# A change to a kernel

A Trainium2 kernel in raw Bass for eight cores. Each change is traced through the code before it is run; then its result is given, and at the end why.

## The inputs

From the reference program:

~~~python
D_MODEL = 1024
BATCH = 1
SEQ = 1024
DEPTH = 1
CHUNK = 64
MEM_LEN = 256
Q_BLOCK = 128
FOX_HEADS = 8
FOX_HEAD_DIM = 64
FOX_WIDTH = FOX_HEADS * FOX_HEAD_DIM
FORGET_BIAS = 2.0
SSM_GROUP = 16
SSM_WIDTH = 512
SSM_GROUPS = SSM_WIDTH // SSM_GROUP
SSM_STATE = 64
DT_MIN = 1e-3
DT_MAX = 1e-1
CA_HEADS = 8
CA_HEAD_DIM = 64
CA_WIDTH = CA_HEADS * CA_HEAD_DIM
CA_LEFT_CHUNKS = 8
CA_BAND = (CA_LEFT_CHUNKS + 1) * CHUNK
REL_MIN = -(CHUNK - 1)
REL_MAX = 4 * CHUNK
N_REL = REL_MAX - REL_MIN + 1
N_BRANCH = 3
XA_HEADS = 4
XA_HEAD_DIM = D_MODEL // XA_HEADS
D_FF = 2816
CONV_WIDTH = 3
DN_ALPHA = (2 * DEPTH) ** 0.25
DN_BETA = (8 * DEPTH) ** -0.25
LN_EPS = 1e-5
NEG_INF = -1e30
_SPLITS = (FOX_WIDTH, FOX_WIDTH, FOX_WIDTH, FOX_HEADS, SSM_WIDTH,
           CA_WIDTH, CA_WIDTH, CA_WIDTH, D_MODEL, D_MODEL, D_MODEL)
N_IN = sum(_SPLITS)
kernel_name = "hybrid_fox_s5_chunkattn_deepnorm"
~~~

The reference program's inputs, by name, type and shape, before any split over the cores:

~~~text
x: float32 [1, 1024, 1024]
mem: float32 [1, 256, 1024]
w_in: float32 [1, 1024, 6664]
b_in: float32 [1, 6664]
ssm_lambda_re: float32 [1, 32, 64]
ssm_lambda_im: float32 [1, 32, 64]
ssm_log_dt: float32 [1, 32]
ssm_b_re: float32 [1, 32, 64, 16]
ssm_b_im: float32 [1, 32, 64, 16]
ssm_c_re: float32 [1, 32, 16, 64]
ssm_c_im: float32 [1, 32, 16, 64]
ssm_d: float32 [1, 512]
ca_rel_bias: float32 [1, 8, 320]
w_fox_o: float32 [1, 512, 1024]
w_ssm_glu: float32 [1, 512, 2048]
w_ca_o: float32 [1, 512, 1024]
w_o: float32 [1, 1024, 1024]
xa_wq: float32 [1, 1024, 1024]
xa_wkv: float32 [1, 1024, 2048]
xa_wo: float32 [1, 1024, 1024]
ffn_w_up: float32 [1, 1024, 5632]
ffn_conv_w: float32 [1, 3, 2816]
ffn_conv_b: float32 [1, 2816]
ffn_w_down: float32 [1, 2816, 1024]
ln_g: float32 [1, 3, 1024]
ln_b: float32 [1, 3, 1024]
~~~

## The kernel

This version passes the check below. Parts that the changes do not touch are left out, as marked.

~~~python
from contextlib import ExitStack
import concourse.bass as bass
from concourse import mybir
F32 = mybir.dt.float32
F32R = mybir.dt.float32r
BF16 = mybir.dt.bfloat16
ALU = mybir.AluOpType
ACT = mybir.ActivationFunctionType
AXX = mybir.AxisListType.X
CORES = 8
P = 128
D = 1024
S = 1024
KD = D // P
# ... lines 15 to 17 left out
PAIRS = HEADS // 2
QN = S // CORES
HALO = 2
# ... lines 21 to 48 left out
STAGES = (("su", 2), ("fk", 2), ("fv", 2), ("ck", 2), ("cv", 2), ("fq", 2), ("cq", 2), ("gs", 4),
          ("glu", 4), ("gate", 8), ("foxo", 2), ("cao", 2), ("km", 4), ("wo", 4), ("vm", 3), ("xq", 4),
# ... lines 51 to 67 left out
                      for j in range(_count)]
PAIR0 = {}
for _m, (_name, _j, _) in enumerate(PAIR_LIST):
    PAIR0.setdefault(_name, _m)
PAIR_PIECE = {m: pcs for m, (_, _, pcs) in enumerate(PAIR_LIST)}
STAGE_PAIRS = {n: [m for m, (s, _, _) in enumerate(PAIR_LIST) if s == n] for n, _ in STAGES[5:]}
SLOT_END = {q // 2: m for m, pcs in PAIR_PIECE.items() for q in pcs}
def ring_place(q):
    return q % RING
UNSCALED = 2
EXTRA_HOMES = ((7, PAIR0["cao"]), (8, PAIR0["km"] - 1), (9, PAIR0["km"] - 1), (10, PAIR0["km"] - 1), (11, PAIR0["km"] - 1),
               (12, PAIR0["vl"]), (13, PAIR0["xo"]))
def homes():
    place, gate = {n: n % RAW_A for n in range(NA)}, {}
    free = [(-1, b) for b in range(7)] + sorted((m, b) for b, m in EXTRA_HOMES)
    for n in range(NA, N_SLOTS):
        gate[n], place[n] = free.pop(0)
        free = sorted(free + [(SLOT_END[n], place[n])])
    return place, gate
HOME, HOME_GATE = homes()
def pair_bank(m):
    name, j, _ = PAIR_LIST[m]
    if name == "vl":
        return 2
    if name in ("gs", "glu", "gate", "foxo", "cao"):
        return (2, 4, 5)[m % 3]
    if name in ("up", "down"):
        return 4 + (m - PAIR0["up"]) % 4
    return 4 + m % 2
PAIR_BANK = [pair_bank(m) for m in range(len(PAIR_LIST))]
PAIR_BEFORE = [max((k for k in range(m) if PAIR_BANK[k] == PAIR_BANK[m]), default=None)
               for m in range(len(PAIR_LIST))]
RAW_KB = (64.5, 72.5, 80.5, 96.5, 88.5, 104.5, 0, 8, 175.75, 189, 133.5, 141.5, 197, 16)
MEM_PAIRS = STAGE_PAIRS["km"] + STAGE_PAIRS["vm"] + STAGE_PAIRS["vl"]
MEM_SLOT = {m: PAIR_PIECE[m][0] // 2 for m in MEM_PAIRS}
MEM_SPLIT_STEP = PAIRS + 1
DOWN_PIECES = [q for m in STAGE_PAIRS["down"] for q in PAIR_PIECE[m]]
WD_RING, WD_AHEAD, WD_FROM = 8, 8, 16
piece_tiles = lambda d: 2 if d % 6 == 5 else 4
ACT_EMPTIES = ("fq", "cq", "gs", "gate", "km", "vm", "vl", "xq")
# ... lines 108 to 113 stand in the diff
BLOCKS += [(1, "u", 1, b) for b in range(NPB)]
OUTER = 7
FFM, FFT = 32, 256
OWN0, U1 = NPB, NPB + 4
SU_BLOCKS = len(BLOCKS)
for _s in range(2):
    BLOCKS += [(SLOT0["fk"] + _s, "fk", 2 * _s + f, c) for f in range(2) for c in range(2)]
for _s in range(2):
    BLOCKS += [(SLOT0["fv"] + _s, "fv", _s, b) for b in range(8)]
for _s in range(2):
    BLOCKS += [(SLOT0["ck"] + _s, "ck", 2 * _s + f, c) for f in range(2) for c in range(2)]
for _s in range(2):
    BLOCKS += [(SLOT0["cv"] + _s, "cv", _s, b) for b in range(6)]
FIRST = {}
for _j, (_s, _, _, _) in enumerate(BLOCKS):
    FIRST.setdefault(_s, _j)
N_BLOCKS = len(BLOCKS)
SPLIT_AFTER = {FIRST.get(_s + 1, N_BLOCKS) - 1: _s for _s in range(1, NA)}
SPLIT_AFTER[U1 + 2] = 0
def block_bank(j):
    if j < OUTER:
        return j if j < OUTER - 1 else 7
    return (j - OUTER) % 4 if j < SU_BLOCKS else j % 3
def bank_before(j):
    return max((i for i in range(j) if block_bank(i) == block_bank(j)), default=None)
SCAN_LAG = 3
HH_TILES, XRES_TILES, MBH_TILES, MBT_TILES = 2, 6, 10, 14
SCAN_BANK, SCAN_RING = 3, 4
assert KD * OWN <= 4 * 2 * VN
TABLE_GROUPS = ST // 2
TURN_AFTER = {FIRST[SLOT0["fk"] + 1] + _h: range(4 * _h, 4 * _h + 4) for _h in range(2)}
G_AFTER = {}
for _t, _b in enumerate([1, 1, 2, 2, 3, 3] + [4, 4, 5, 6, 7, 8, 9, 10, 10, 11]):
    G_AFTER.setdefault(FIRST[SLOT0["fk"] + 1] + _b, []).append(_t)
assert FIRST[SLOT0["fv"]] == FIRST[SLOT0["fk"] + 1] + 4
SCAN_AFTER = {FIRST[SLOT0["fv"] + 1] + 4 + 5 * k // 4: k for k in range(ST + SCAN_LAG)}
TWO_LAG = 2
TWO_AFTER = {FIRST[SLOT0["fv"] + 1] + 4 + 5 * n // 2: n for n in range(ST // 2 + TWO_LAG)}
UNITS = [("fox", -1)] + [("fox", h) for h in range(HEADS)] + [("ca", -1)] + [("ca", h) for h in range(HEADS)]
N_UNITS = len(UNITS)
STEPS = [[0]] + [[2 * i + 1, 2 * i + 2] for i in range(PAIRS)]
# ... lines 155 to 183 left out
def hybrid_layer(nc, xT, x_own, memT, w_slots, w_ff, b_ff, b_cols, su_bias, valid_u, valid_k, fox_halo_mask,
                 ca_mask, ca_halo_mask, halo_on, g_row, b_row, back_count, lam_re, lam_im, log_dt, b_re, b_im, c_re, c_im,
                 ssm_d, rel, rel_halo, conv, ln_cols, cum_scratch, out):
    with ExitStack() as ctx:
        sem = lambda name: ctx.enter_context(nc.semaphore(name))
# ... lines 189 to 210 left out
        IDN, ONES = at("IDN", 184, P), at("ONES", 184.5, P)
# ... lines 212 to 230 left out
        RAWS = [at(f"RAW{b}", kb, 2048) for b, kb in enumerate(RAW_KB)]
        SB = at("SB", 16, 2 * S)
        MB = [at(f"MB{b}", kb, S) for b, kb in enumerate((24, 28, 8, 12))]
# ... lines 234 to 236 left out
        HT = at("HT", 48.3125, 2 * P)
# ... lines 238 to 258 left out
        WDH = [at(f"WDH{b}", kb, PC, F32R) for b, kb in enumerate((35.5, 39.5, 52, 57, 165.5, 171.75, 125, 129.25))]
# ... lines 260 to 266 left out
        PS = ctx.enter_context(nc.psum_tensor("PS", [P, 8 * HALF], F32))
        bank = lambda b: PS[:, b * HALF:(b + 1) * HALF]
# ... lines 269 to 296 left out
        pair_done, pr_act, pr_dve = sem("pair_done"), sem("pair_emptied_by_act"), sem("pair_emptied_by_dve")
# ... lines 298 to 315 left out
        s_ready, s_sum, nmax, exp_done, rsum, p_ready = (sem("att_" + n) for n in (
            "scores", "summed", "nmax", "exp", "rsum", "p_ready"))
# ... lines 318 to 325 left out
        lns = [{n: sem(f"ln{k}_{n}") for n in ("mean", "centred", "squared", "var", "veps", "sqrt", "rstd",
                                               "normed0", "normed", "scaled0",
                                               "scaled", "masked")} for k in range(2)]
        ln3 = {n: sem("ln3_" + n) for n in ("params", "turned", "copied", "stats", "step", "sqrt",
                                              "scaled", "shifted")}
        xa = {n: sem("xa_" + n) for n in ("s", "max", "nmax", "exp", "rsum", "p", "t", "copied",
# ... lines 332 to 353 left out
        def emptied(m):
            return (pr_act if PAIR_LIST[m][0] in ACT_EMPTIES else pr_dve), emptied_count(m)
        def wait_banks(eng, m):
            if PAIR_BEFORE[m] is not None:
                eng.wait_ge(*emptied(PAIR_BEFORE[m]))
# ... lines 359 to 361 left out
        def act_mem_split(act):
            act.wait_ge(mem_loaded, 16)
            act.wait_ge(pv, HEADS)
            for h in range(2):
                c = slice(h * 4 * MEM, (h + 1) * 4 * MEM)
                act.activation(MH[:, c], MRAW[:, c], ACT.Copy).then_inc(mem_hi, 1)
        def dve_mem_split(dve):
            for h in range(2):
                c = slice(h * 4 * MEM, (h + 1) * 4 * MEM)
                dve.wait_ge(mem_hi, h + 1)
                dve.tensor_tensor(ML[:, c], MRAW[:, c], MH[:, c].bitcast(F32), ALU.subtract).then_inc(mem_lo, 1)
        def act_kv_split(act, i):
            n = MEM_SLOT[MEM_PAIRS[i]]
            act.wait_ge(raw[HOME[n]], 16 * loads_before(n))
            if i >= 2:
                act.wait_ge(pair_done, MEM_PAIRS[i - 2] + 1)
            else:
                act.wait_ge(pv, 2 * HEADS)
            for h in range(2):
                c = slice(h * PC, (h + 1) * PC)
                act.activation(WKH[i % 2][:, c], RAWS[HOME[n]][:, c], ACT.Copy).then_inc(mem_hi, 1)
        def dve_kv_split(dve, i):
            n = MEM_SLOT[MEM_PAIRS[i]]
            for h in range(2):
                c = slice(h * PC, (h + 1) * PC)
                dve.wait_ge(mem_hi, 2 + 2 * i + h + 1)
                dve.tensor_tensor(WKL[HOME[n]][:, c], RAWS[HOME[n]][:, c], WKH[i % 2][:, c].bitcast(F32),
                                  ALU.subtract).then_inc(mem_lo, 1)
        def wait_pair(eng, m):
            eng.wait_ge(pair_done, m + 1)
        def pe_pair(pe, m, x, ready=None):
            dst = pair_out(m)
            nk = x.shape[1]
            wait_banks(pe, m)
            wait_loaded(pe, m)
            for f in range(2):
                for k in range(nk):
                    if ready and f == 0 and k % 4 == 0:
                        pe.wait_ge(*ready(k // 4))
                    w = raw_piece(PAIR_PIECE[m][k // 4])
                    c0 = k % 4 * 256 + f * P
                    t = slice(HALO if f and PAIR_LIST[m][0] == "up" else 0, OWN)
                    mm = pe.matmul(dst[:, f, t], w[:, c0:c0 + P], x[:, k, t], start=(k == 0), stop=(k == nk - 1))
            mm.then_inc(pair_done, 1)
        def pe_unscaled_pair(pe, m):
            dst = pair_out(m, OWN + 1)
            wait_banks(pe, m)
            wait_loaded(pe, m)
# ... lines 410 to 416 stand in the diff
            mm.then_inc(pair_done, 1)
        def pe_su_bias(pe, j):
            _, _, a, b = BLOCKS[j]
            for part in (SUBH, SUBL):
                mm = pe.matmul(bank(block_bank(j))[:, 0:256], VROWR[:, P * b:P * b + P],
                               part[:, 256 * a:256 * a + 256], start=False, stop=(part is SUBL))
            mm.then_inc(blk_done, 1)
        def pe_first(pe):
            pe.wait_ge(wff_clear, 1)
            for _ in range(12):
                pe.matmul(bank(7)[:, 0:P], ONES[:, :], ONES[:, :], start=True, stop=True)
            for k in range(KD):
                for x_, w_, done in ((xh, wh, x_hi), (xh, wl, w0_lo), (xl, wh, x_lo)):
                    pe.wait_ge(done, k + 1)
                    for b in range(OUTER):
                        pe.matmul(bank(block_bank(b))[:, 0:256], x_[:, k, P * b:P * b + P], w0_slice(w_, k),
                                  start=(k == 0 and x_ is xh and w_ is wh), stop=False)
            pe.wait_ge(sub_hi, 2)
            pe.wait_ge(sub_lo, 1)
            for j in range(OUTER):
                pe_su_bias(pe, j)
            pe.wait_ge(wff_ready, 1)
            pe.wait_ge(xraw[KD - 1], 32)
            for k in range(KD):
                for c in range(S // FFT):
                    x0 = k * NX + K0 + FFT * c
                    mm = pe.matmul(bank(6)[FFM * c:FFM * c + FFM, 0:FFT], wf[:, k, :], XRAW[:, x0:x0 + FFT],
                                   start=(k == 0), stop=(k == KD - 1))
            mm.then_inc(ff_done, 1)
        def pe_own(pe, j):
            s, _, a, _ = BLOCKS[j]
            if j == OWN0 + 2:
                pe.wait_ge(raw[HOME[1]], 16)
            pe.wait_ge(blk_free, bank_before(j) + 1)
            for k in range(KD):
                w = raw_piece(2 * s + k // 4)
                c0 = k % 4 * 256 + a % 2 * P
                mm = pe.matmul(bank(block_bank(j))[:, 0:OWN], w[:, c0:c0 + P],
                               XRAW[:, k * NX + PRIOR:(k + 1) * NX], start=(k == 0), stop=(k == KD - 1))
            mm.then_inc(blk_done, 1)
        def pe_block(pe, j):
# ... lines 458 to 463 left out
            for k in range(KD):
                q, kk = 2 * s + k // 4, k % 4
                if kind in ("u", "fv", "cv"):
                    p0 = {"u": P * b, "fv": K0 + P * b, "cv": CA0 + (64 + P * (b - 1) if b else 0)}[kind]
                    w = slice(kk * 256, kk * 256 + 256)
# ... lines 469 to 472 left out
                else:
                    p0, n = {"fk": (K0 + HALF * b, HALF),
                             "ck": (CA0 + CK_CHUNK * b, CK_CHUNK)}[kind]
                    w = slice(kk * 256 + a % 2 * P, kk * 256 + a % 2 * P + P)
                    for i, (w_, x_) in enumerate(((wh, xh), (wh, xl), (wl, xh))):
# ... lines 478 to 483 left out
        def act_block(act, j):
            s, kind, a, b = BLOCKS[j]
            src = bank(block_bank(j))
            act.wait_ge(blk_done, j + 1)
            if kind in ("u", "fv", "cv"):
                dst = {"u": utok, "fv": vf, "cv": vc}[kind][:, b, 256 * a:256 * a + 256]
                act.activation(dst, src[:, 0:256], ACT.Copy).then_inc(blk_free, 1)
            else:
# ... lines 492 to 496 left out
                act.activation(dst, src[:, 0:n], ACT.Identity, bias=BC[:, c:c + 1],
# ... lines 498 to 510 left out
        def dve_prior(dve, t):
            g = bank(4 + t % 2)[:, 0:32 * NPB].rearrange("p (n c) -> p n c", c=16)
            b = lambda c: BBC[:, c * 256 + 16 * t:c * 256 + 16 * t + 16].unsqueeze(1).to_broadcast(
# ... lines 514 to 529 left out
        def pe_scan_in(pe, n):
# ... lines 531 to 534 left out
            for m in range(2):
                for k in (2 * n, 2 * n + 1):
                    i, tau = divmod(k, 4)
                    r = slice(32 * tau, 32 * tau + 32)
# ... lines 539 to 542 left out
        def pe_scan_out(pe, n):
# ... lines 544 to 547 left out
            for m in range(2):
                for k in (2 * n, 2 * n + 1):
                    r = slice(32 * (k % 4), 32 * (k % 4) + 32)
# ... lines 551 to 554 left out
        def dve_scan(dve, k):
# ... lines 556 to 566 left out
            if 0 <= k - 1 < ST:
# ... lines 568 to 572 left out
                decay = SP[:, 6 * ST + j:6 * ST + j + 1].to_broadcast([P, OWN])
# ... lines 574 to 618 left out
        def pe_scores(pe, step):
# ... lines 620 to 627 left out
            if h < 0:
                pe.wait_ge(qbd_ready, 1 if kind == "fox" else 2)
                for c in range(0, n, HALF):
                    w = min(HALF, n - c)
                    for p in range(PAIRS):
                        g = slice(HW * p, HW * p + HW)
# ... lines 634 to 638 left out
            for c in range(0, n, HALF):
                w = min(HALF, n - c)
                last = c + w == n
                for u in units:
                    r = slice(HD * (UNITS[u][1] % 2), HD * (UNITS[u][1] % 2) + HD)
# ... lines 644 to 652 left out
        def pe_turn(pe, u, g):
            if g == 0:
                pe.wait_ge(p_ready, u + 1)
            src = prob_tile(u)
            for i, (col, _) in enumerate(turns(u)[g]):
                mm = pe.transpose(turn_bank(u, g)[:, i * P:(i + 1) * P], src[:, col:col + P], IDN[:, :])
            mm.then_inc(t_ready, 1)
        def act_turn(act, u, g):
# ... lines 661 to 663 left out
            src = turn_bank(u, g)[:, 0:n * P].rearrange("p (b q) -> p b q", q=P)
            act.wait_ge(t_ready, 2 * u + g + 1)
            if h < 0:
                c0 = (0 if kind == "fox" else P) + 16 * b0
                act.activation(HT[:, c0:c0 + 16 * n].rearrange("p (b g r) -> p b g r", g=PAIRS, r=4),
                               src.rearrange("p b (g r) -> p b g r", r=HW)[:, :, :, 0:4],
                               ACT.Copy).then_inc(t_copied, 1)
            else:
# ... lines 672 to 674 left out
                act.activation(pt[:, h % 2, b0:b0 + n, HALO:OWN], src, ACT.Copy).then_inc(t_copied, 1)
        def pool_halo_cols(pool, i):
# ... lines 677 to 681 left out
            src = HT[:, c0 + 16 * b0:c0 + 16 * (b0 + n)].rearrange("p (b g q e) -> p g e b q", g=PAIRS, q=HALO, e=2)
            pool.tensor_copy(pt[:, :, 0:n, 0:HALO], src[:, i % PAIRS]).then_inc(ht_copied, 1)
        def pe_values(pe, step):
# ... lines 685 to 694 left out
            for b in range(8 if kind == "fox" else 6):
                for u in units:
                    h = UNITS[u][1]
                    hh = h % 2
                    rows, cols = slice(HD * hh, HD * hh + HD), slice(HD * h, HD * h + HD)
# ... lines 700 to 726 left out
            act.activation(dst[:, p, :], bank(3)[:, 0:OWN], ACT.Identity,
                           bias=BC[:, c:c + 1]).then_inc(o_copied, 1)
        def dve_rowmax(dve, u):
            kind, h = UNITS[u]
            n, b, c0 = unit_width(u), u % 2, score_col(u)
            if h < 0:
                dve.wait_ge(halo_ready, 1 if kind == "fox" else 2)
                bias = MBH[:, 0:n]
            else:
                v = head_index(u)
                if kind == "fox":
                    dve.wait_ge(mb_fox[v % MB_RING], 16 * (v // MB_RING + 1))
                else:
                    dve.wait_ge(ca_ready, v - HEADS + 1)
                bias = MB[v % MB_RING][:, 0:n]
                if v >= 2:
                    dve.wait_ge(t_ready, 2 * (unit_of_head(v - 2) + 1))
            dve.wait_ge(s_ready, u + 1)
            dve.tensor_tensor_reduce(prob_tile(u)[:, 0:n], PS[:, c0:c0 + n], bias, 1.0, LOWEST, ALU.add, ALU.max,
                                     MX[:, b:b + 1]).then_inc(s_sum, 1)
            dve.wait_ge(s_sum, u + 1)
            dve.tensor_scalar(MX[:, 2 + b:3 + b], MX[:, b:b + 1], -1.0, None, ALU.mult).then_inc(nmax, 1)
        def act_exp(act, u):
            n, b = unit_width(u), u % 2
            x = prob_tile(u)[:, 0:n]
            act.wait_ge(nmax, u + 1)
            act.activation(x, x, ACT.Exp, bias=MX[:, 2 + b:3 + b],
                           accum_out=MX[:, 4 + b:5 + b]).then_inc(exp_done, 1)
        def dve_normalise(dve, u):
            n, b = unit_width(u), u % 2
            x = prob_tile(u)[:, 0:n]
            dve.wait_ge(exp_done, u + 1)
            dve.reciprocal(MX[:, 6 + b:7 + b], MX[:, 4 + b:5 + b]).then_inc(rsum, 1)
            dve.wait_ge(rsum, u + 1)
            dve.tensor_scalar(x, x, MX[:, 6 + b:7 + b], None, ALU.mult).then_inc(p_ready, 1)
        def pe_sums(pe, dst, src, w, ready, done):
            for k in range(KD):
                if k % 2 == 0:
                    pe.wait_ge(*ready(k // 2))
# ... lines 766 to 776 stand in the diff
            pe_sums(pe, bank(0), x, w, ready, lns[which]["mean"])
            pe_variance(pe, which, x2, w)
# ... lines 779 to 787 stand in the diff
            t = lambda j: LNT[:, j * OWN:j * OWN + w]
            dve.wait_ge(ln["var"], 1)
            dve.tensor_scalar(t(0), bank(1)[:, 0:w], EPS[which], None, ALU.add).then_inc(ln["veps"], 1)
            dve.wait_ge(ln["sqrt"], 1)
            chain(dve.reciprocal(t(2), t(1)))
            chain(dve.tensor_tensor(t(3), t(2), t(2), ALU.mult))
            chain(dve.tensor_tensor(t(3), t(3), t(0), ALU.mult))
            chain(dve.tensor_scalar(t(3), t(3), -0.5, 1.5, ALU.mult, ALU.add))
            dve.tensor_tensor(t(2), t(2), t(3), ALU.mult).then_inc(ln["rstd"], 1)
            dve.wait_ge(ln["rstd"], 1)
            ln_normalise(dve, which, x, w, 0).then_inc(ln["normed0"], 1)
            dve.wait_ge(ln["normed0"], 1)
            for k in range(4):
                sc = dve.tensor_scalar(y[:, k, :], x[:, k, :], ln_col(which, 0, k), ln_col(which, 1, k), ALU.mult,
# ... lines 802 to 808 stand in the diff
        def ln_col(which, c, k):
            return LNC[:, (2 * which + c) * KD + k:(2 * which + c) * KD + k + 1]
        def ln_normalise(eng, which, x, w, h):
            return eng.tensor_tensor(x[:, halves_of(h), :], x[:, halves_of(h), :],
                                     LNT[:, 2 * OWN:2 * OWN + w].unsqueeze(1).to_broadcast([P, 4, w]), ALU.mult)
        def pool_ln_end(pool, which, x, w):
            pool.wait_ge(lns[which]["rstd"], 1)
            ln_normalise(pool, which, x, w, 1).then_inc(lns[which]["normed"], 1)
# ... lines 817 to 826 stand in the diff
            cp.then_inc(lns[1]["squared"], 1)
        def act_ln_sqrt(act, which, w):
            ln = lns[which]
            act.wait_ge(ln["veps"], 1)
            act.activation(LNT[:, OWN:OWN + w], LNT[:, 0:w], ACT.Sqrt).then_inc(ln["sqrt"], 1)
        def act_ln_scale(act, which, x, y, w):
            ln = lns[which]
            act.wait_ge(ln["normed"], 1)
            for k in range(4, KD):
                act.activation(y[:, k, :], x[:, k, :], ACT.Identity, bias=ln_col(which, 1, k),
                               scale=ln_col(which, 0, k)).then_inc(ln["scaled"], 1)
        def dve_ln_mask(dve):
            ln = lns[1]
            for h in range(2):
                ks = halves_of(h)
                dve.wait_ge(*((ln["scaled"], 4) if h else (ln["scaled0"], 1)))
                dve.tensor_scalar(xf[:, ks, 0:HALO], xf[:, ks, 0:HALO], DC[:, 6:7], None,
                                  ALU.mult).then_inc(ln["masked"], 1)
        ptx = v4(PTX, 2, 2, OWN)
# ... lines 846 to 852 stand in the diff
                        mm = pe.matmul(bank(X_BANK[0])[XHW * h:XHW * h + XHW, 0:MEM], qx[:, 2 * h + c2, 0:XHW],
                                       km[:, 2 * h + c2, :], start=(c2 == 0), stop=(c2 == 1))
            else:
                for c in range(2 * u - 2, 2 * u):
# ... lines 857 to 892 stand in the diff
            else:
                if u >= 3:
                    act.wait_ge(xa["pv"], u - 2)
# ... lines 896 to 902 stand in the diff
            if h == XH_HEADS - 1:
                pe.wait_ge(*emptied(PAIR0["vl"]))
            for c2 in range(2):
                f0 = (2 * h + c2) * P
                for c in range(2):
                    mm = pe.matmul(x_out(h)[:, c2, :], vm[:, c, f0:f0 + P], ptx[:, h % 2, c, :],
                                   start=(c == 0), stop=(c == 1))
            mm.then_inc(xa["pv"], 1)
        def act_x_values(act, h):
            act.wait_ge(xa["pv"], h + 1)
            act.activation(oxp[:, 2 * h:2 * h + 2, :], x_out(h), ACT.Copy).then_inc(xa["out"], 1)
        quarter = lambda t, j: t[:, j * 256:(j + 1) * 256]
        stat = lambda j: STATS[:, 24 + j:25 + j]
        def pe_turn_residual(pe):
            pe.wait_ge(lns[1]["masked"], 2)
            for k in range(KD):
                mm = pe.transpose(bank(2 + k // 4)[:, k % 4 * P:(k % 4 + 1) * P], xf[:, k, HALO:OWN], IDN[:, :])
                if k % 4 == 3:
                    mm.then_inc(ln3["turned"], 1)
        def act_residual(act):
            for h in range(2):
                act.wait_ge(ln3["turned"], h + 1)
                act.activation(XFT[:, h * HALF:(h + 1) * HALF], bank(2 + h), ACT.Copy).then_inc(ln3["copied"], 1)
        def pe_down(pe, m):
            wait_banks(pe, m)
            dst = bank(PAIR_BANK[m])[:, 0:256]
            j = m - PAIR0["down"]
            for k in range(FF_TILES):
                d = 6 * j + k // 4
                if k % 4 == 0:
                    pe.wait_ge(wd_lo, d + 1)
                if j == 0:
                    pe.wait_ge(hp_lo, k + 1)
                c0 = k % 4 * 256
                whi = WDH[d % WD_RING][:, c0:c0 + 256]
                q = PAIR_PIECE[m][k // 4]
                wlo = WDL[HOME[q // 2]][:, q % 2 * PC + c0:q % 2 * PC + c0 + 256]
                for i, (x, w) in enumerate(((HPH, whi), (HPH, wlo), (HPL, whi))):
                    mm = pe.matmul(dst, hp_tile(x, k), w, start=(k == 0 and i == 0), stop=(k == FF_TILES - 1 and i == 2))
# ... lines 942 to 947 left out
        def act_hp_split(act, k):
            act.wait_ge(*emptied(STAGE_PAIRS["up"][k]))
# ... lines 950 to 954 left out
        def act_down_split(act, d):
# ... lines 956 to 959 left out
            if d >= WD_RING:
                j, h = divmod(d - WD_RING, 6)
                if h == 5:
                    act.wait_ge(pair_done, PAIR0["down"] + j + 1)
# ... lines 964 to 974 left out
        def dve_down(dve, m):
            j = m - PAIR0["down"]
            if j == 0:
                dve.wait_ge(ln3["copied"], 2)
# ... lines 979 to 981 left out
            dve.wait_ge(*emptied(m))
# ... lines 983 to 1038 left out
        def _(pool):
# ... lines 1040 to 1043 left out
            pool.memset(IDN[:, :], 0.0)
# ... lines 1045 to 1049 left out
            pool.affine_select(out=IDN[:, :], in_=IDN[:, :], compare_op=ALU.not_equal, fill=1.0,
# ... lines 1051 to 1062 left out
            for dst, src in small:
                pool.dma_start(dst, src).then_inc(params, 16)
# ... lines 1065 to 1088 left out
            pool.memset(CAMH[:, :], 0.0).then_inc(halo_clear, 1)
            pool.wait_ge(halo_clear, 3)
            for r in range(4):
                pool.dma_start(CAMH[r:P:HW, :], halo_rows(ca_halo_mask, r)).then_inc(masks_in, 16)
            pool.memset(QBD["fox"][:, :], 0.0)
            pool.memset(QBD["ca"][:, :], 0.0).then_inc(pool_set, 1)
            pool.wait_ge(blk_done, N_BLOCKS)
            def rows(v):
                b = v % MB_RING
                if v >= MB_RING:
                    pool.wait_ge(s_sum, unit_of_head(v - MB_RING) + 1)
                if v < HEADS:
                    pool.dma_start(MB[b][:, :], cum_scratch[v:v + 1, :].partition_broadcast(P)).then_inc(mb_fox[b], 16)
                else:
                    pool.dma_start(MB[b][:, 0:CAQ], rel[v - HEADS]).then_inc(mb_ca[b], 16)
            def mask_rows(v):
                b = v % MB_RING
                pool.wait_ge(masks_in, 80)
                pool.wait_ge(mb_ca[b], 16 * ((v - HEADS) // MB_RING + 1))
                pool.tensor_tensor(MB[b][:, 0:CAQ], MB[b][:, 0:CAQ], CAM[:, :], ALU.add).then_inc(ca_ready, 1)
            for v in range(MB_RING):
                rows(v)
            for i in range(HEADS):
                pool_halo_cols(pool, i)
                for v in range(2 * i + MB_RING, min(2 * i + MB_RING + 2, 2 * HEADS)):
                    rows(v)
                if i == 0:
                    pool.wait_ge(s_sum, 1)
                    for r in range(4):
                        pool.dma_start(MBH[r:P:HW, 0:CAH], halo_rows(rel_halo, r)).then_inc(halo_in, 16)
                elif i == 1:
                    pool.wait_ge(halo_in, 192)
                    pool.wait_ge(masks_in, 80)
                    pool.tensor_tensor(MBH[:, 0:CAH], MBH[:, 0:CAH], CAMH[:, :], ALU.add).then_inc(halo_ready, 1)
                    pool.dma_start(MRAW[:, :].rearrange("p (k t) -> p k t", k=KD),
                                   memT.rearrange("k p t -> p k t")).then_inc(mem_loaded, 16)
                if HEADS <= 2 * i + 2 < 2 * HEADS:
                    pool.wait_ge(p_ready, unit_of_head(2 * i + 1) + 1)
                    for v in range(2 * i + 2, 2 * i + 4):
                        mask_rows(v)
# ... lines 1129 to 1135 stand in the diff
                pool.tensor_copy(ptx[:, h % 2, :, 0:HALO], src[:, :, h, :]).then_inc(xa["halo_cols"], 1)
            pool.wait_ge(xa["s"], XH_HEADS + 1)
            for dst, src in ((GROW, g_row), (BROW, b_row)):
                pool.dma_start(dst[:, :], src.partition_broadcast(P)).then_inc(ln3["params"], 16)
            pool_ln_end(pool, 1, rt, OWN)
        @block.scalar
        def _(act):
            act.dma_start(WFF[:, :], w_ff).then_inc(wff_loaded, 16)
            for dst, src in ((SP[:, 0:16], lam_re), (SP[:, 16:32], lam_im), (SP[:, 32:48], log_dt)):
                act.dma_start(dst, src).then_inc(rates, 16)
            act.dma_start(VROW[32:33, :], valid_u).then_inc(sub_loaded, 16)
            act.dma_start(SUB[32:33, :], su_bias).then_inc(sub_loaded, 16)
            act.wait_ge(wff_loaded, 16)
            act.wait_ge(wff_clear, 1)
            act.activation(wf[:, :, 0:8], v3(WFF, KD, 8), ACT.Copy).then_inc(wff_ready, 1)
            for k in range(KD):
                act.wait_ge(xraw[k], 32)
                act.activation(w0_slice(wh, k), w0_slice(raw_piece, k), ACT.Copy).then_inc(w0_hi, 1)
                act.activation(xh[:, k, :], XRAW[:, k * NX:(k + 1) * NX], ACT.Copy).then_inc(x_hi, 1)
                if k == 0:
                    act.wait_ge(rates, 48)
                    act.activation(spv(4), spv(2), ACT.Exp).then_inc(sa, 1)
                elif k == 1:
                    act.wait_ge(su, EXP_STEP)
                    act.activation(spv(6), spv(5), ACT.Exp).then_inc(sa, 1)
                    act.activation(spv(23), spv(5), ACT.Exp, scale=float(P)).then_inc(sa, 1)
                elif k == 4:
                    act.wait_ge(su, SIN_STEP)
                    act.activation(spv(11), spv(9), ACT.Sin)
                    act.activation(spv(12), spv(10), ACT.Sin).then_inc(sa, 1)
            act.wait_ge(sub_loaded, 32)
            act.wait_ge(bias_clear, 3)
            act.activation(SUBH[32:33, :], SUB[32:33, :], ACT.Copy).then_inc(sub_hi, 1)
            act.activation(VROWR[32:33, :], VROW[32:33, :], ACT.Copy).then_inc(sub_hi, 1)
            for q in range(2, RING):
                split_hi(act, q)
            for j in range(OWN0):
                act_block(act, j)
            act.wait_ge(params, 16 * N_SMALL)
            for j in range(OWN0, U1):
# ... lines 1176 to 1206 left out
            def after_pair(m):
                stage, j, _ = PAIR_LIST[m]
                two = slice(2 * j, 2 * j + 2)
# ... lines 1210 to 1225 left out
                elif stage == "glu":
                    if j >= 2:
                        act.wait_ge(*emptied(m - 2))
# ... lines 1229 to 1231 left out
                elif stage == "xq":
# ... lines 1233 to 1240 left out
            for step, (before, behind) in enumerate(FILL):
# ... lines 1242 to 1256 left out
            for i, m in enumerate(STAGE_PAIRS["km"]):
                after_pair(m)
                act_kv_split(act, i + 2)
            for j, m in enumerate(STAGE_PAIRS["vm"]):
# ... lines 1261 to 1268 left out
            for m in STAGE_PAIRS["xq"]:
                after_pair(m)
            for u in range(XH_HEADS + 1):
                act_x_exp(act, u)
            for u in range(XH_HEADS + 1):
                act_x_turn(act, u)
                if u >= 2:
                    act_x_values(act, u - 2)
                if u == 2:
                    after_pair(PAIR0["vl"])
            act_x_values(act, XH_HEADS - 1)
            act.wait_ge(xa["out"], XH_HEADS)
# ... lines 1281 to 1285 left out
            for i, m in enumerate(STAGE_PAIRS["up"]):
# ... lines 1287 to 1302 left out
        def _(pe):
# ... lines 1304 to 1306 left out
            for j in range(U1, N_BLOCKS):
                if j == FIRST[SLOT0["fk"]]:
# ... lines 1309 to 1311 left out
                    for c in range(2):
                        for i in range(4):
                            t, q = divmod(4 * c + i, 2)
                            mm = pe.transpose(bank(6 + c)[:, i * P:(i + 1) * P],
                                              BP[:, q * 512 + t * P:q * 512 + (t + 1) * P], IDN[:, :])
                        mm.then_inc(bt_turned, 1)
                pe_block(pe, j)
                for n in TURN_AFTER.get(j, ()):
# ... lines 1320 to 1325 left out
                    for i in range(4):
                        mm = pe.transpose(bank(4 + n % 4)[:, i * P:(i + 1) * P],
                                          TT_[:, (4 * g + i) * P:(4 * g + i + 1) * P], IDN[:, :])
# ... lines 1329 to 1356 left out
            pe.wait_ge(*emptied(PAIR0["cq"] + 1))
            for step, (before, behind) in enumerate(FILL):
                for u in STEPS[step]:
                    pe_turn(pe, u, 0)
                    pe_turn(pe, u, 1)
                for m in before:
                    filler(m)
                if step + 1 < len(STEPS):
                    pe_scores(pe, step + 1)
                pe_values(pe, step)
                for m in behind:
                    filler(m)
            for m in STAGE_PAIRS["cao"]:
                filler(m)
            mh, ml = v3(MH, KD, MEM), v3(ML, KD, MEM)
            def memory_pair(m):
                dst = pair_out(m, 256)
                i = MEM_PAIRS.index(m)
                whi, wlo = WKH[i % 2], WKL[HOME[MEM_SLOT[m]]]
                wait_banks(pe, m)
                for f in range(2):
                    fs = slice(f * P, (f + 1) * P)
                    for k in range(KD):
                        if f == 0 and k % 4 == 0:
                            pe.wait_ge(mem_lo, 2 + 2 * i + k // 4 + 1)
                        ks = slice(k * 256, (k + 1) * 256)
                        for t, (w, x) in enumerate(((whi, mh), (whi, ml), (wlo, mh))):
                            a, b = ((w[:, ks][:, fs], x[:, k, :]) if PAIR_LIST[m][0] == "km"
                                    else (x[:, k, fs], w[:, ks]))
                            mm = pe.matmul(dst[:, f, :], a, b, start=(k == 0 and t == 0), stop=(k == KD - 1 and t == 2))
                mm.then_inc(pair_done, 1)
            pe.wait_ge(mem_lo, 2)
            for m in STAGE_PAIRS["km"]:
                memory_pair(m)
            for m in STAGE_PAIRS["wo"]:
                pe_pair(pe, m, mgd, lambda i: (merged, 2 * i + 2))
            for j, m in enumerate(STAGE_PAIRS["vm"]):
                memory_pair(m)
                if j == 0:
                    pe_sums(pe, bank(0), rt, OWN, lambda i: emptied(PAIR0["wo"] + i), lns[0]["mean"])
                elif j == 1:
# ... lines 1398 to 1404 stand in the diff
            for u in range(XH_HEADS + 1):
                pe_x_turn(pe, u)
                if u >= 2:
                    pe_x_values(pe, u - 2)
            pe_x_values(pe, XH_HEADS - 1)
            for m in STAGE_PAIRS["xo"]:
                pe_pair(pe, m, oxp, lambda i: (xa["out"], 2 * i + 2))
            pe_ln(pe, 1, rt, sq, OWN, lambda i: emptied(PAIR0["xo"] + i))
            for i, m in enumerate(STAGE_PAIRS["up"]):
                if i == 2:
                    pe_turn_residual(pe)
                if i < UNSCALED:
                    pe_unscaled_pair(pe, m)
                else:
                    pe_pair(pe, m, xf, lambda i: (lns[1]["masked"], i + 1))
            for m in STAGE_PAIRS["down"]:
                pe_down(pe, m)
        @block.vector
        def _(dve):
            count = {"su": 0, "dv": 0}
            def link(ins):
                count["su"] += 1
                ins.then_inc(su, 1)
                dve.wait_ge(su, count["su"])
            def chain(ins):
                count["dv"] += 1
                ins.then_inc(dv, 1)
                dve.wait_ge(dv, count["dv"])
            v = spv
            E = lambda c, m: PRM[:, :].rearrange("p (t n) -> p t n", n=NPRM)[:, :, 8 * c + m]
            Eb = lambda c, m, n: PRM[:, :].rearrange("p (t n) -> p t n", n=NPRM)[
                :, :, 8 * c + m:8 * c + m + 1].to_broadcast([P, ST, n])
            TT, TS, STT = dve.tensor_tensor, dve.tensor_scalar, dve.scalar_tensor_tensor
            def rates_in():
                link(dve.memset(DC[:, 5:6], 1.0))
                dve.wait_ge(rates, 48)
                link(TS(v(3), v(0), -1e-4, None, ALU.min))
                dve.wait_ge(sa, 1)
                link(TT(v(5), v(3), v(4), ALU.mult))
# ... lines 1444 to 1527 left out
            gb = lambda a: v(a).unsqueeze(2).to_broadcast([P, 16, 16])
# ... lines 1529 to 1531 left out
            for c, (x1, x2, op) in enumerate(((br, bi, ALU.subtract), (bi, br, ALU.add))):
                TT(t3(BTMP[:, 0:256]), x2, gb(20), ALU.mult)
                link(TT(t3(BBAR[:, c * 256:(c + 1) * 256]), x1, gb(19), ALU.mult))
                link(TT(BBC[:, c * 256:(c + 1) * 256], BBAR[:, c * 256:(c + 1) * 256], BTMP[:, 0:256], op))
                for g in range(2):
                    r = slice(64 * g, 64 * g + 64)
# ... lines 1538 to 1562 left out
            def forget_sums():
# ... lines 1564 to 1566 left out
                link(dve.tensor_tensor_scan(FFE[0:8, :], DC[0:8, 5:6].to_broadcast([8, S]),
# ... lines 1568 to 1570 left out
            def start_state():
# ... lines 1572 to 1576 left out
                last = lambda c: vt[:, :, c, P - 1:P].to_broadcast([P, ST, NPB])
# ... lines 1578 to 1619 left out
            def after_pair(m):
                stage, j, _ = PAIR_LIST[m]
                two = slice(2 * j, 2 * j + 2)
# ... lines 1623 to 1629 left out
                if stage == "glu":
                    g, t = gates[:, 8 + j, :], tg[:, j % 2, 0, :]
                    dve.wait_ge(glu_sig, j + 1)
                    if j == 0:
                        dve.wait_ge(*emptied(STAGE_PAIRS["gs"][-1]))
                    STT(tg[:, j % 2, 1, :], t, 1.0, ps[:, 0, :], ALU.add, ALU.mult).then_inc(pr_dve, 1)
                    dve.wait_ge(*emptied(m))
                    chain(STT(g, g, 1.0, tg[:, j % 2, 1, :], ALU.add, ALU.mult))
                elif stage == "foxo":
                    g = gates[:, two, :]
                    if j == 0:
                        dve.wait_ge(*emptied(STAGE_PAIRS["gate"][-1]))
                    STT(g, g, 1.0, ps, ALU.add, ALU.mult).then_inc(pr_dve, 1)
                    dve.wait_ge(*emptied(m))
                    chain(STT(g, gates[:, 8 + 2 * j:10 + 2 * j, :], 0.5, g, ALU.mult, ALU.add))
                elif stage == "cao":
                    g = gates[:, 16 + 2 * j:18 + 2 * j, :]
                    STT(g, g, 1.0, ps, ALU.add, ALU.mult).then_inc(pr_dve, 1)
                    dve.wait_ge(*emptied(m))
# ... lines 1649 to 1653 left out
            def halo_queries(kind, q):
                dve.wait_ge(*emptied(PAIR0["fq" if kind == "fox" else "cq"] + 1))
                for h in range(HEADS):
                    p, hh = divmod(h, 2)
                    r = slice(HD * hh, HD * hh + HD)
# ... lines 1659 to 1666 left out
            for step, (before, behind) in enumerate(FILL):
# ... lines 1668 to 1678 left out
            for m in STAGE_PAIRS["cao"]:
                after_pair(m)
                if m - PAIR0["cao"] in (0, 3):
                    dve_kv_split(dve, (m - PAIR0["cao"]) // 3)
# ... lines 1683 to 1686 left out
            for j, m in enumerate(STAGE_PAIRS["vm"]):
# ... lines 1688 to 1694 left out
            for m in STAGE_PAIRS["xq"]:
                after_pair(m)
            for u in range(XH_HEADS + 1):
                dve_x_max(dve, u)
            for u in range(XH_HEADS + 1):
                dve_x_normalise(dve, u)
# ... lines 1701 to 1708 left out
            for i, m in enumerate(STAGE_PAIRS["up"]):
# ... lines 1710 to 1714 left out
                if i < UNSCALED:
# ... lines 1716 to 1719 left out
                    dve.tensor_copy(shift.unsqueeze(2), ps[:, :, OWN:OWN + 1])
# ... lines 1721 to 1747 left out
            for j, m in enumerate(STAGE_PAIRS["down"]):
# ... lines 1749 to 1752 left out
def kernel(**inputs):
# ... lines 1754 to 1770 left out
    mats = {"foxo": g["w_fox_o"][0], "cao": g["w_ca_o"][0], "wo": g["w_o"][0], "km": kv[:, :D], "vm": kv[:, D:], "vl": kv[:, D + 3 * 256:],
            "xq": g["xa_wq"][0], "xo": g["xa_wo"][0], **{n: w for n, (w, _) in part.items()}}
# ... lines 1773 to 1841 left out
~~~

## The check

Each version is built for the chip and then run in the instruction-level simulator with its race detector on. The run must end, and the outputs must be finite and agree with the reference within bounds. A version can fail by a data race, a semaphore race, a deadlock, NaN or inf, wrong values, a read of memory that it has not written, or a refusal by the build. The simulator fills memory that was never written with NaN and refuses most reads of bytes that still belong to an earlier tile.

## Change 1, to the kernel above

~~~diff
--- before.py
+++ after.py
@@ -108,6 +108,7 @@
 def emptied_count(m):
     act = PAIR_LIST[m][0] in ACT_EMPTIES
     return sum((PAIR_LIST[k][0] in ACT_EMPTIES) == act for k in range(m + 1))
+X_ORDER = (1, 2, 0, 3, 4)
 X_BANK, XT_BANK, XV_BANK = (0, 1, 4, 5, 6), (7, 6), (0, 1)
 CK_CHUNK = CAK // 2
 BLOCKS = [(0, "u", 0, b) for b in range(NPB)] + [(f // 2, "o", f, 0) for f in range(4)]
@@ -410,7 +411,7 @@
             for f in range(2):
                 for k in range(KD):
                     if f == 0 and k % 4 == 0:
-                        pe.wait_ge(*((lns[1]["squared"] if k else lns[1]["centred"]), 3))
+                        pe.wait_ge(*((lns[1]["squared"] if k else lns[1]["centred"]), 5))
                     w = raw_piece(PAIR_PIECE[m][k // 4])
                     c0 = k % 4 * 256 + f * P
                     mm = pe.matmul(dst[:, f, :], w[:, c0:c0 + P], cg[:, k, :], start=(k == 0), stop=(k == KD - 1))
@@ -766,11 +767,13 @@
                 mm = pe.matmul(dst[:, 0:w], ONES[:, :], src[:, k, :], start=(k == 0), stop=(k == KD - 1))
             mm.then_inc(done, 1)
         halves_of = lambda h: slice(4 * h, 4 * h + 4)
+        ln_parts = lambda which: [slice(c, c + (4, 2)[which]) for c in range(0, KD, (4, 2)[which])]
         def pe_variance(pe, which, x2, w):
             ln = lns[which]
+            n = (4, 2)[which]
             for k in range(KD):
-                if k % 4 == 0:
-                    pe.wait_ge(ln["squared"], k // 4 + 1)
+                if k % n == 0:
+                    pe.wait_ge(ln["squared"], k // n + 1)
                 mm = pe.matmul(bank(1)[:, 0:w], ONES[:, :], x2[:, k, :], start=(k == 0), stop=(k == KD - 1))
             mm.then_inc(ln["var"], 1)
         def pe_ln(pe, which, x, x2, w, ready):
@@ -779,9 +782,9 @@
         def dve_ln_begin(dve, which, x, w):
             ln = lns[which]
             dve.wait_ge(ln["mean"], 1)
-            for h in range(2):
-                dve.tensor_tensor(x[:, halves_of(h), :], x[:, halves_of(h), :],
-                                  bank(0)[:, 0:w].unsqueeze(1).to_broadcast([P, 4, w]),
+            for ks in ln_parts(which):
+                dve.tensor_tensor(x[:, ks, :], x[:, ks, :],
+                                  bank(0)[:, 0:w].unsqueeze(1).to_broadcast([P, (4, 2)[which], w]),
                                   ALU.subtract).then_inc(ln["centred"], 1)
         def dve_ln_end(dve, which, x, y, w, chain):
             ln = lns[which]
@@ -802,7 +805,7 @@
                                        ALU.add)
             sc.then_inc(ln["scaled0"], 1)
         def dve_ln_gain(dve):
-            dve.wait_ge(lns[1]["centred"], 1)
+            dve.wait_ge(lns[1]["centred"], 2)
             for k in range(4):
                 cp = dve.tensor_scalar(cg[:, k, 0:OWN], rt[:, k, :], ln_col(1, 0, k), None, ALU.mult)
             cp.then_inc(lns[1]["centred"], 1)
@@ -817,10 +820,9 @@
         def act_ln_begin(act, which, x, x2, w):
             ln = lns[which]
             act.activation(WARM[:, :], DC[:, 5:6], ACT.Sqrt)
-            for h in range(2):
-                act.wait_ge(ln["centred"], h + 1)
-                act.activation(x2[:, halves_of(h), :], x[:, halves_of(h), :], ACT.Square).then_inc(
-                    ln["squared"], 1)
+            for i, ks in enumerate(ln_parts(which)):
+                act.wait_ge(ln["centred"], i + 1)
+                act.activation(x2[:, ks, :], x[:, ks, :], ACT.Square).then_inc(ln["squared"], 1)
         def act_ln_gain(act):
             for k in range(4, KD):
                 cp = act.activation(cg[:, k, 0:OWN], rt[:, k, :], ACT.Copy, scale=ln_col(1, 0, k))
@@ -846,7 +848,9 @@
         km, vm = v3(KM, KD, MEM), v3(VM, 2, D)
         x_prob = lambda u: SXH[:, :] if u == 0 else SX[:, (u - 1) * MEM:u * MEM]
         x_col = lambda r, j, u: MXX[r, j * (XH_HEADS + 1) + u:j * (XH_HEADS + 1) + u + 1]
-        def pe_x_scores(pe, u):
+        def pe_x_scores(pe, n):
+            u = X_ORDER[n]
+            pe.wait_ge(*emptied(PAIR0["xq"] + (u - 1 if u else 3)))
             if u == 0:
                 for c2 in range(2):
                     for h in range(XH_HEADS):
@@ -857,36 +861,38 @@
                     mm = pe.matmul(bank(X_BANK[u])[:, 0:MEM], qx[:, c, HALO:OWN], km[:, c, :],
                                    start=(c == 2 * u - 2), stop=(c == 2 * u - 1))
             mm.then_inc(xa["s"], 1)
-        def dve_x_max(dve, u):
-            r = slice(0, P)
-            dve.wait_ge(xa["s"], u + 1)
+        def dve_x_max(dve, n):
+            u, r = X_ORDER[n], slice(0, P)
+            dve.wait_ge(xa["s"], n + 1)
             dve.reduce_max(x_col(r, 0, u), bank(X_BANK[u])[r, 0:MEM], AXX).then_inc(xa["max"], 1)
-            dve.wait_ge(xa["max"], u + 1)
+            dve.wait_ge(xa["max"], n + 1)
             dve.tensor_scalar(x_col(r, 1, u), x_col(r, 0, u), -1.0, None, ALU.mult).then_inc(xa["nmax"], 1)
-        def act_x_exp(act, u):
-            r = slice(0, P)
-            act.wait_ge(xa["nmax"], u + 1)
+        def act_x_exp(act, n):
+            u, r = X_ORDER[n], slice(0, P)
+            act.wait_ge(xa["nmax"], n + 1)
             act.activation(x_prob(u)[r, :], bank(X_BANK[u])[r, 0:MEM], ACT.Exp, bias=x_col(r, 1, u),
                            accum_out=x_col(r, 2, u)).then_inc(xa["exp"], 1)
-        def dve_x_normalise(dve, u):
-            r = slice(0, P)
-            dve.wait_ge(xa["exp"], u + 1)
+        def dve_x_normalise(dve, n):
+            u, r = X_ORDER[n], slice(0, P)
+            dve.wait_ge(xa["exp"], n + 1)
             dve.reciprocal(x_col(r, 3, u), x_col(r, 2, u)).then_inc(xa["rsum"], 1)
-            dve.wait_ge(xa["rsum"], u + 1)
+            dve.wait_ge(xa["rsum"], n + 1)
             x = x_prob(u)[r, :]
             dve.tensor_scalar(x, x, x_col(r, 3, u), None, ALU.mult).then_inc(xa["p"], 1)
-        def pe_x_turn(pe, u):
-            pe.wait_ge(xa["p"], u + 1)
-            if u == 1:
+        def pe_x_turn(pe, n):
+            u = X_ORDER[n]
+            pe.wait_ge(xa["p"], n + 1)
+            if n == 1:
                 pe.wait_ge(xa["exp"], XH_HEADS + 1)
-            if u >= 2:
-                pe.wait_ge(xa["copied"], u - 1)
+            if n >= 2:
+                pe.wait_ge(xa["copied"], n - 1)
             for c in range(2):
-                mm = pe.transpose(bank(XT_BANK[u % 2])[:, c * P:(c + 1) * P], x_prob(u)[:, c * P:(c + 1) * P], IDN[:, :])
+                mm = pe.transpose(bank(XT_BANK[n % 2])[:, c * P:(c + 1) * P], x_prob(u)[:, c * P:(c + 1) * P], IDN[:, :])
             mm.then_inc(xa["t"], 1)
-        def act_x_turn(act, u):
-            src = bank(XT_BANK[u % 2])[:, 0:2 * P].rearrange("p (b q) -> p b q", q=P)
-            act.wait_ge(xa["t"], u + 1)
+        def act_x_turn(act, n):
+            u = X_ORDER[n]
+            src = bank(XT_BANK[n % 2])[:, 0:2 * P].rearrange("p (b q) -> p b q", q=P)
+            act.wait_ge(xa["t"], n + 1)
             if u == 0:
                 act.activation(HTX[:, :].rearrange("p (b h q) -> p b h q", b=2, h=XH_HEADS),
                                src.rearrange("p b (h r) -> p b h r", r=XHW)[:, :, :, 0:HALO], ACT.Copy).then_inc(xa["copied"], 1)
@@ -896,7 +902,7 @@
                 act.activation(ptx[:, (u - 1) % 2, :, HALO:OWN], src, ACT.Copy).then_inc(xa["copied"], 1)
         x_out = lambda h: bank(XV_BANK[h % 2]).rearrange("p (c n) -> p c n", c=2)[:, :, 0:OWN]
         def pe_x_values(pe, h):
-            pe.wait_ge(xa["copied"], h + 2)
+            pe.wait_ge(xa["copied"], X_ORDER.index(max(h + 1, 2)) + 1 if h > 1 else X_ORDER.index(0) + 1)
             pe.wait_ge(xa["halo_cols"], h + 1)
             if h >= 2:
                 pe.wait_ge(xa["out"], h - 1)
@@ -1129,7 +1135,7 @@
             pool.wait_ge(pv, 2 * HEADS)
             pool_ln_end(pool, 0, rt, OWN)
             for h in range(XH_HEADS):
-                pool.wait_ge(xa["copied"], 1)
+                pool.wait_ge(xa["copied"], X_ORDER.index(0) + 1)
                 if h >= 2:
                     pool.wait_ge(xa["pv"], h - 1)
                 src = HTX[:, :].rearrange("p (b h q) -> p b h q", q=HALO, h=XH_HEADS)
@@ -1398,7 +1404,6 @@
                     pe_variance(pe, 0, sq, OWN)
             for m in STAGE_PAIRS["xq"]:
                 pe_pair(pe, m, xf, lambda i: (lns[0]["scaled"], 4) if i else (lns[0]["scaled0"], 1))
-            pe.wait_ge(*emptied(PAIR0["xq"] + 3))
             for u in range(XH_HEADS + 1):
                 pe_x_scores(pe, u)
             memory_pair(PAIR0["vl"])
~~~

### Trace

1. The diff, hunk by hunk:
 - New `X_ORDER = (1, 2, 0, 3, 4)`.
 - `pe_unscaled_pair`: wait on `lns[1]` centred/squared goes from 3 to 5.
 - `ln_parts` and `pe_variance`: LN 1 in four parts of two tiles, LN 0 still in two parts of four; semaphore `squared`.
 - `dve_ln_begin`: the same parts, bank 0 broadcast to 4 or 2 tiles; semaphore `centred`.
 - `dve_ln_gain`: `centred` wait 1 becomes 2.
 - `act_ln_begin`: the same parts, semaphore `squared`.
 - `pe_x_scores`: position `n` maps to unit `u`, with a per-unit wait on an emptied xq pair; banks `X_BANK`.
 - `dve_x_max`, `act_x_exp`, `dve_x_normalise`, `pe_x_turn`, `act_x_turn`: semaphores count by `n`, data by `u`, turn bank by `n % 2`.
 - `pe_x_values` and the Pool halo loop: `copied` targets recomputed through `X_ORDER.index`.
 - PE main program: `pe.wait_ge(*emptied(PAIR0["xq"] + 3))` ahead of the score loop is removed.

2. LN 1 counts. `ln_parts(1)` is 0:2, 2:4, 4:6, 6:8. `dve_ln_begin` raises `centred` to 4 and `dve_ln_gain` adds one, making 5. `act_ln_begin` raises `squared` to 4 and `act_ln_gain` adds one, making 5. The unscaled pair waits for 5 on each, which is the full total. Does the gain wait of 2 cover its reads? It reads `rt[:, k, :]` for k 0 to 3, written by parts 0 and 1, so `centred` 2 covers them exactly. The total of 5 comes after the four begins on one engine, so no other increment can fill it.

3. `pe_variance` for which = 1: n = 2, waits at k = 0, 2, 4, 6 for 1, 2, 3, 4; the last `act_ln_begin` part posts 4. For which = 0: n = 4, waits 1 and 2, as posted. Broadcast shapes `[P, 2, w]` against `x[:, ks, :]` with two tiles agree. Could the in-place `ln_normalise` overtake a Square? It waits on `rstd`, which follows `var`, which follows `squared` 4. Closed.

4. The turn side. n = 0, 1, 2, 3, 4 gives u = 1, 2, 0, 3, 4. Turn banks are 7, 6, 7, 6, 7. Bank 6 also holds unit 4's scores; at n = 1 the PE waits `xa["exp"]` 5, so that read is over. At n = 2 the wait is `copied` 1, so bank 7 has been drained.

5. Values. For h = 0 and 1 the `copied` target is `X_ORDER.index(0) + 1` = 3, covering units 1, 2 and 0. For h = 2 it is index(3) + 1 = 4, for h = 3 it is 5. The ACT copy for u = 3 overwrites ptx slot 0 after `pv` 1, u = 4 slot 1 after `pv` 2. Does this lock up? PE reaches values 0 after turn n = 2; ACT copies n = 2 before `act_x_values(0)`, Pool needs only `copied` 3. The chain moves, so no cycle shows here. Pool's first `HTX` read waits on 3, and unit 0 is the third copy in ACT order, so those bytes are written.

6. Score side, data. `pe_x_scores(0)`: u = 1, reads qx tiles 0 and 1, waits `emptied(PAIR0["xq"] + 0)`. `pe_x_scores(1)`: u = 2, tiles 2 and 3, waits `+ 1`. n = 2: u = 0, reads every head, waits `+ 3`. n = 3: u = 3, `+ 2`. n = 4: u = 4, `+ 3`. With pair j giving tiles 2j and 2j + 1, each qx read has its producer's wait. The exact ACT store lines for xq are left out, but `xq` stands in `ACT_EMPTIES`, so the reader of its banks is ACT.

7. Score side, destination banks. `X_BANK = (0, 1, 4, 5, 6)`: n = 0 writes bank 1, n = 1 writes bank 4, n = 2 bank 0, n = 3 bank 5, n = 4 bank 6. Which banks do xq pairs hold? `pair_bank` falls through to `4 + m % 2`, so four consecutive pairs alternate between banks 4 and 5. Bank 4 thus holds either xq pairs 0 and 2, or pairs 1 and 3, by the parity of `PAIR0["xq"]`. The listing that fixes the parity is partly left out, so both cases are followed.

8. What has PE waited for when it reaches n = 1? `pe_pair` calls `wait_banks`, which waits on `PAIR_BEFORE`, the previous pair in the same bank. xq pair 2 waits for pair 0 emptied, xq pair 3 for pair 1 emptied. After pair 3 the PE knows only that pairs 0 and 1 are drained. `pe_x_scores(0)` asks `+ 0` and `pe_x_scores(1)` asks `+ 1`, both already met, so neither adds anything. Formerly the removed line held `+ 3` before any score.

9. Even parity: bank 4 holds pair 2 and nothing has waited on `emptied(xq + 2)`. Odd parity: bank 4 holds pair 3, finished just before the scores, and nothing has waited on `emptied(xq + 3)`. Either way ACT's evacuation read of bank 4 is unordered with the `start=True` matmul of unit 2 into bank 4, columns 0 to 255. Is there another order? ACT reads after `pair_done`, but the PE needs the reverse edge, and the first one, `+ 3`, comes at n = 2, after the write. `memory_pair(PAIR0["vl"])` comes later still.

10. Consequence. The Trainium skill's PSUM page says two engines on one bank and quadrant at once collide with an error, and that the hardware does not arbitrate. The matmul writes all 128 partitions, so the quadrants coincide with ACT's read. With odd parity, the matmuls of unit 1 are only two, so unit 2 starts while ACT is still on pair 3, and q values could also be overwritten before being read.

11. Of the remaining destinations, bank 5 at n = 3 comes after `+ 3` was met at n = 2, so both banks are drained then. Bank 1 at n = 0 was last used by the LN 0 variance, whose reader precedes `rstd` and therefore the scaled x that xq consumed. These two are closed.

12. Weighing. The layer-norm counts and the reordered turn counts balance. The fault is the bank 4 write of unit 2 against ACT's unfinished read of an xq pair, unordered for either parity. Wrong values would be a later consequence; the race detector should report the unordered pair first. The forecast is a data race.

Verdict before the run: it fails with a data race (chance of passing: 4 in 100).

### Result

The version failed with a data race.

~~~text
PsumBankConflict: PSUM bank conflict (core 0): Activation READ(PS) and the earlier PE WRITE(PS) both use PSUM bank 4, partitions 0-31, and nothing orders them: the earlier instruction is PE instruction #2817 and engine Activation is only synchronized with PE instructions through #2813.
Prior Instruction I-4639 :  PE Matmult out=[dt.float32@PS_set+2048:[[4096, 128], [1, 256]]] in=[dt.float32@KM_149_set+768:[[2048, 128], [1, 256]], dt.float32@QX_151_set+392:[[1040, 128], [1, 128]]] start_tensor_calc=False stop_tensor_calc=True tile_size=(128, 128) tile_position=(0, 0)  update:S[xa_s]++1
Current Instruction I-1233 : ACT Activation wait:S[pair_done]>=47 out=[dt.float32@QX_151_set+780:[[1040, 128], [1, 260]]] in=[dt.float32@PS_set+2048:[[4096, 128], [1, 260]], 0, 1, 0] func=ActivationFunctionType.Copy  update:S[pair_emptied_by_act]++1
~~~

## Trying a fix

Step 9, odd parity: ACT's `pair_done` >= 47 read of bank 4 into QX+780 drains xq pair 3, while PE #2817 is unit 2's second matmul there. Unit 2 must use a drained bank: exchanging it with unit 0's, whose n = 2 wait is `+ 3`, keeps the early start.

~~~diff
--- before.py
+++ after.py
@@ -110,5 +110,5 @@
     return sum((PAIR_LIST[k][0] in ACT_EMPTIES) == act for k in range(m + 1))
 X_ORDER = (1, 2, 0, 3, 4)
-X_BANK, XT_BANK, XV_BANK = (0, 1, 4, 5, 6), (7, 6), (0, 1)
+X_BANK, XT_BANK, XV_BANK = (4, 1, 0, 5, 6), (7, 6), (0, 1)
 CK_CHUNK = CAK // 2
 BLOCKS = [(0, "u", 0, b) for b in range(NPB)] + [(f // 2, "o", f, 0) for f in range(4)]
~~~

Units 1 and 2 now write banks 1 and 0, whose LN 0 readers finished before the xq input existed. Unit 0 writes bank 4 and unit 3 bank 5 only after `+ 3`. Values reuse banks 0 and 1 after `xa["exp"]` 5, so the exchange changes no count. A left-out use of `X_BANK`, or a fault in the layer-norm or reordered turn counts hidden by the first, remains possible; a pass is likely. Chance of passing: 88 in 100.

The patched version passed the check.

The run confirms that exchanging the banks of units 0 and 2 removes the reported conflict and shows no second fault; the patched version was not run on a chip. The patch cures the fault: unit 2's write no longer meets ACT's evacuation of pair 3. It adds no wait and gives up no part of the change. Another place would be the wait in `pe_x_scores`, asking `+ 3` for unit 2 as well, which would give up that unit's early start.

## Why change 1 failed

The rule: before the PE rewrites a bank, it must be ordered after the bank's last reader, by a wait of its own there or through waits already met. For unit 2 the wait on the data that its matmuls read is not enough, because its operands and its destination belong to different xq pairs. Before the change, the removed line made the PE wait for all four xq pairs to be emptied before any score.

The fault could also show on a chip. The Trainium skill's PSUM page says that such collisions, when the two accesses overlap, are not arbitrated, raise an error and mostly return wrong data to the reader. Without an overlap in time, a write that came first would still overwrite pair 3's q values before ACT read them.

The trace in hindsight. The forecast was right, and by the right cause. Steps 7 to 9 decided it, and they hold.

Step 7 left the parity open because the listing is partly left out; the message settles it. `pair_done` 47 gives m = 46, so `PAIR0["xq"]` = 46 − 3 = 43 is odd. Step 10 says unit 2 "starts while ACT is still on pair 3"; the message does not show that overlap in time, only that the PE write was recorded before the ACT read and that nothing orders the two, which is all the verdict needs.

The counts of 5 for `centred` and `squared`, and the `copied` targets 3, 3, 4, 5, recount correctly, and the patched version passed with them unchanged. Steps 6 and 11 rest partly on left-out ACT lines.

To carry over. When one wait ahead of a loop is replaced by waits inside it that follow the data each trip reads, check for each trip's destination PSUM bank that some wait already met covers the last reader of that bank.
